# A change to a kernel

A Trainium2 kernel in Tile. Each change is traced through the code before it is run; then its result is given, and at the end why.

## The inputs

From the reference program:

~~~python
D_MODEL = 1024
BATCH = 1
SEQ = 512
DEPTH = 2
CHUNK = 64
HGRN_BLOCK = 16
SB_BLOCK = 128
N_EVEN = (DEPTH + 1) // 2
N_ODD = DEPTH // 2
A_HEADS = 4
A_DK = 128
A_DV = 128
A_QK = A_HEADS * A_DK
A_V = A_HEADS * A_DV
B_HEADS = 4
B_HD = 128
B_WIDTH = B_HEADS * B_HD
P_EVEN = 2 * A_QK + 2 * A_V + 3 * B_WIDTH
MIX_EVEN = A_V + B_WIDTH
C_HEADS = 8
C_DQK = 64
C_DV = 128
C_QK = C_HEADS * C_DQK
C_V = C_HEADS * C_DV
C_CONV = 4
P_ODD = 2 * C_QK + 2 * C_V + 2 * C_HEADS
FFN_DIM = 2816
FFN_CONV = 3
EPS = 1e-6
kernel_name = 'hybrid_hgrn2_stickbreak_mlstm_convglu'
_drawn_inputs = setup_inputs
def setup_inputs(seed: int = 0) -> dict:
    key = jax.random.key(seed)
    ks = jax.random.split(key, 24)
    def nrm(k, shape, scale):
        return jax.random.normal(k, shape, jnp.float32) * scale
    d = D_MODEL
    gate_b = jnp.concatenate([
        nrm(ks[13], (N_ODD, C_HEADS), 0.1),
        jnp.linspace(3.0, 6.0, C_HEADS, dtype=jnp.float32)[None, :] + nrm(ks[14], (N_ODD, C_HEADS), 0.1)], axis=-1)
    return {
        'x': nrm(ks[0], (BATCH, SEQ, d), 1.0),
        'c': nrm(ks[1], (BATCH, d), 1.0),
        'ada_w': nrm(ks[2], (DEPTH, d, 6 * d), 0.5 * d ** -0.5),
        'ada_b': nrm(ks[3], (DEPTH, 6 * d), 0.02),
        'norm_mix_g': 1.0 + nrm(ks[4], (DEPTH, d), 0.02),
        'norm_ffn_g': 1.0 + nrm(ks[5], (DEPTH, d), 0.02),
        'even_w_in': nrm(ks[6], (N_EVEN, d, P_EVEN), d ** -0.5),
        'even_w_out': nrm(ks[7], (N_EVEN, MIX_EVEN, d), MIX_EVEN ** -0.5),
        'hgrn_lb': nrm(ks[8], (N_EVEN, A_QK), 0.5),
        'hgrn_norm_g': 1.0 + nrm(ks[9], (N_EVEN, A_V), 0.02),
        'odd_w_in': nrm(ks[10], (N_ODD, d, P_ODD), d ** -0.5),
        'odd_conv_w': nrm(ks[11], (N_ODD, C_CONV, 2 * C_QK), C_CONV ** -0.5),
        'odd_conv_b': nrm(ks[12], (N_ODD, 2 * C_QK), 0.02),
        'odd_gate_b': gate_b,
        'odd_norm_g': 1.0 + nrm(ks[15], (N_ODD, C_V), 0.02),
        'odd_w_out': nrm(ks[16], (N_ODD, C_V, d), C_V ** -0.5),
        'ffn_w_in': nrm(ks[17], (DEPTH, d, 2 * FFN_DIM), d ** -0.5),
        'ffn_conv_w': nrm(ks[18], (DEPTH, FFN_CONV, FFN_DIM), FFN_CONV ** -0.5),
        'ffn_conv_b': nrm(ks[19], (DEPTH, FFN_DIM), 0.02),
        'ffn_w_out': nrm(ks[20], (DEPTH, FFN_DIM, d), FFN_DIM ** -0.5),
        'final_g': 1.0 + nrm(ks[21], (d,), 0.02),
    }
def setup_inputs(seed=0):
    import zlib
    import numpy as np
    out = dict(_drawn_inputs(seed))
    spreads = {}
    factors = {'norm_mix_g': 6.407,
     'norm_ffn_g': 6.259,
     'hgrn_norm_g': 8.0,
     'odd_conv_b': 64.0,
     'odd_norm_g': 200.0,
     'ffn_conv_b': 8.0,
     'final_g': 20.989}
    for name, (base, spread) in spreads.items():
        noise = np.random.default_rng([zlib.crc32(name.encode()), seed]).standard_normal(out[name].shape)
        drawn = base * np.exp(spread * noise) if base else spread * noise
        out[name] = jnp.asarray(drawn.astype(out[name].dtype))
    for name, factor in factors.items():
        out[name] = (out[name] * factor).astype(out[name].dtype)
    return out
~~~

## The kernel

This version passes the check below. Parts that the changes do not touch are left out, as marked.

~~~python
from contextlib import ExitStack, nullcontext
import concourse.bass as bass
import concourse.tile as tile
from concourse import mybir
from concourse.masks import make_identity
from concourse._compat import with_exitstack
F32 = mybir.dt.float32
F32R = mybir.dt.float32r
U8 = mybir.dt.uint8
AF = mybir.ActivationFunctionType
ALU = mybir.AluOpType
P = 128
D = 1024
T = 512
KD = D // P
NCH = T // P
F = 2816
NF = F // P
# ... lines 19 to 27 left out
                  ("fconv_w", 132), ("fconv_b", 44), ("gate_b", 1)):
    PAR[_name] = _n
    _n += _w
NPAR = _n
@with_exitstack
# ... lines 33 to 44 stand in the diff
    uid = [0]
    def nm(s):
        uid[0] += 1
        return f"{s}_{uid[0]}"
    def wt(name, shape=None, dt=F32):
        t = work.tile([P, 520], dt, tag="w", name=nm(name))
        if shape is None:
            return t[:, 0:T]
        n = 1
        for d in shape[1:]:
            n *= d
        t = t[:shape[0], 0:n]
        return t if len(shape) == 2 else t.rearrange("p (a b) -> p a b", a=shape[1])
    def ps_acc():
        return acc.tile([P, T], F32, tag="acc", name=nm("acc"))
    def ps_mx():
        return mxp.tile([P, T], F32, tag="mx", name=nm("mx"))
    def drain(gen, hooks=None):
        for i, _ in enumerate(gen):
            if hooks and i in hooks:
                hooks[i]()
# ... lines 66 to 95 left out
    def ada_chunk(layer, cb):
        a = wt("adaacc")
        before = ada_open[:]
        del ada_open[:]
        for k2 in range(4):
# ... lines 101 to 103 left out
            for i2 in range(2):
# ... lines 105 to 107 left out
                else:
                    nc.vector.scalar_tensor_tensor(a, r[:, i2, :], cs[:, k:k + 1], a, op0=ALU.mult, op1=ALU.add)
            if k2 == 3 and before:
                ada_open.extend(before)
                ada_close()
            yield 0
        ada_open.append((layer, cb, a))
    ada_open = []
    def ada_close():
        while ada_open:
            layer, cb, a = ada_open.pop(0)
            ps = ps_mx()
            for j in range(4):
                nc.tensor.transpose(ps[:, j * P:(j + 1) * P], a[:, j * P:(j + 1) * P], ident)
            o = layer * 48 + cb * 4
            nc.vector.tensor_reduce(mod[:, o:o + 4], ps.rearrange("p (j r) -> p j r", j=4), mybir.AxisListType.X,
                                    ALU.add)
            nc.vector.tensor_add(mod[:, o:o + 4], mod[:, o:o + 4], pc("ada_b", o, 4))
    def ada_many(layer, chunks):
        for cb in chunks:
            yield from ada_chunk(layer, cb)
    def modc(layer, part, j):
        o = layer * 48 + part * 8 + j
        return mod[:, o:o + 1]
    def make_affine(layer, which, j0=0, n=KD):
        g = pc("mix_g" if which == 0 else "ffn_g", layer * 8 + j0, n)
# ... lines 134 to 153 stand in the diff
        nc.vector.tensor_copy(hi, src)
        nc.vector.tensor_sub(lo, src, hi.bitcast(F32))
        return hi, lo
    def mm3(out, ah, al, bh, bl, start, stop):
        nc.tensor.matmul(out, ah, bh, start=start, stop=False)
# ... lines 159 to 165 stand in the diff
                ts = slice(hf * 256, hf * 256 + 256)
# ... lines 167 to 174 stand in the diff
            return
        for s in range(tiles):
# ... lines 177 to 197 stand in the diff
        def __init__(self, t0, n, split=False):
            self.t0, self.n, self.count, self.split = t0, n, 0, split
            self.sl = slice(t0, t0 + n)
        def add(self, j):
            s = small.tile([P, 256], F32, tag="sq", name=nm("sq"))[:, :self.n]
            nc.scalar.activation(s, x[j][:, self.sl], AF.Square)
            self.count += 1
            if self.count == 1:
                self.acc = small.tile([P, 256], F32, tag="sqa", name=nm("sqa"), bufs=2)[:, :self.n]
                self.first = s
            elif self.count == 2:
                nc.gpsimd.tensor_add(self.acc, self.first, s)
            elif self.count < KD or not self.split:
# ... lines 211 to 215 left out
        def rstd(self):
            return rstd_of(self.ps, self.n // P)
    def ssq_of(parts, nt):
        ps = ps_mx()
        with behind():
            for t in range(nt):
                for i, s in enumerate(parts):
# ... lines 223 to 225 left out
    def rstd_of(ps, nt):
        v = small.tile([P, NCH], F32, tag="nv", name=nm("nv"))[:, :nt]
        nc.scalar.activation(v, ps[:, 0:nt], AF.Identity, bias=eps_t, scale=1.0 / D)
        r = small.tile([P, NCH], F32, tag="nr", name=nm("nr"))[:, :nt]
        nc.gpsimd.tensor_tensor(r, v, mhalf[:, :nt], op=ALU.pow)
        rb = ps_mx()
        with behind():
            for t in range(nt):
                nc.tensor.transpose(rb[:, t * P:(t + 1) * P], r[:, t:t + 1].to_broadcast([P, P]), ident)
        return rb[:, :nt * P]
    class Handoff:
        last = False
# ... lines 238 to 243 stand in the diff
                make_affine(self.layer, self.which)
# ... lines 245 to 265 stand in the diff
    def halves_out(w, row0, kn, acts, layer, which, hand, i0, i1, ksplit=None):
        cols = 512 if kn <= 4 else 256
        nb = cols // P
        n = D // cols
        held = {}
        hooks = hand.hooks(0, i0, i1)
        for hf in range(2):
            st = hand.st[hf] = Stat(hf * 256, 256, hand.last and hf == 1)
            done = 0
# ... lines 275 to 281 stand in the diff
                    ranges = [range(ksplit), range(ksplit, kn)]
                for ks_ in ranges:
                    for s in range(nb):
                        if pss[s] is None:
                            pss[s] = ps_acc()[:, :256]
# ... lines 287 to 294 stand in the diff
                        j = cb * nb + s
                        x_update(ps, layer, which, j, st.sl)
                        st.add(j)
                        if hf == 1 and done in hooks:
                            hooks[done]()
# ... lines 300 to 311 stand in the diff
        ssq = small.tile([P, NCH], F32, tag="hs", name=nm("hs"))
        for t in range(NCH):
            junk = small.tile([P, P], F32, tag="junk", name=nm("junk"), bufs=2)
            if scales is None:
                nc.scalar.activation(junk, ops_list[t], AF.Square, accum_out=ssq[:, t:t + 1])
            else:
                nc.scalar.activation(junk, ops_list[t], AF.Square, scale=scales[:, t:t + 1], accum_out=ssq[:, t:t + 1])
        r = small.tile([P, NCH], F32, tag="hr", name=nm("hr"))
        nc.gpsimd.tensor_scalar(r, ssq, P * EPS, None, op0=ALU.add)
        nc.gpsimd.tensor_tensor(r, r, mhalf, op=ALU.pow)
        return r
    def weave(chains, cover, width=2):
# ... lines 324 to 326 left out
        while active or pending:
            while len(active) < width and pending and pending[0][0]():
                active.append(pending.pop(0)[1]())
# ... lines 330 to 335 left out
            while n > 0 and not done:
# ... lines 337 to 342 left out
    def hgrn_head(hd, q, Q, f, k, va, sgs, out):
        ST = wt("ST", [P, NCH, P])
        dps = ps_mx()
        for c in range(NCH):
            s = slice(c * P, (c + 1) * P)
# ... lines 348 to 351 left out
        pb = f
        for l in range(LEVELS):
            m = 1 << l
            nb = P // (2 * m)
            lps = ps_mx()
            for c in range(NCH):
                s = slice(c * P, (c + 1) * P)
                qu = Q[:, s].rearrange("p (b two m) -> p b two m", two=2, m=m)[:, :, 1, :]
                nc.tensor.matmul(lps[:, c * 64:(c + 1) * 64].rearrange("p (b m) -> p b m", m=m), k[:, s], qu,
                                 start=True, stop=True)
            pv = pb[:, 0:T // m].rearrange("p (b two) -> p b two", two=2)
            nbt = nb * NCH
            Qv = Q.rearrange("p (b two m) -> p b two m", two=2, m=m)
# ... lines 365 to 371 stand in the diff
                ST.rearrange("p c (b two m) -> p (c b) two m", two=2, m=m)[:, :, 1, :],
                masks[:, l, :].rearrange("p (b m) -> p b m", m=m),
                lps[:, 0:256].rearrange("p (b m) -> p b m", m=m))
            yield HG_STEP
        off = wt("off", [P, 2, P])
        offb = wt("offb", [P, 2, 256])
        p7 = ps_mx()
# ... lines 379 to 381 left out
        for i in range(2):
            nc.vector.tensor_scalar_mul(Q[:, (2 * i + 1) * P:(2 * i + 2) * P], Q[:, (2 * i + 1) * P:(2 * i + 2) * P],
                                        pb[:, 2 * i:2 * i + 1])
            nc.vector.tensor_scalar_mul(k[:, 2 * i * P:(2 * i + 1) * P], k[:, 2 * i * P:(2 * i + 1) * P],
                                        pb[:, 2 * i + 1:2 * i + 2])
        nc.scalar.copy(off, p7[:, 0:256].rearrange("p (a t) -> p a t", a=2))
        yield HG_STEP
        p8 = ps_mx()
# ... lines 390 to 392 left out
        nc.scalar.copy(offb, p8.rearrange("p (a t) -> p a t", a=2))
        yield HG_STEP
        ops = ps_mx()
        hs = slice(hd * P, (hd + 1) * P)
        for c in range(NCH):
            terms = [(ST[:, c, :], c)]
            if c % 2 == 1:
                terms.append((off[:, c // 2, :], c - 1))
# ... lines 401 to 420 left out
    def sb_head(hd, q, k, vb, out):
        sc = float(P) ** -0.5
        AT = [wt("AT") for _ in range(NCH)]
        for qb in range(NCH):
# ... lines 425 to 445 left out
            for kb in range(qb + 1):
                nc.scalar.copy(AT[kb][:, qb * P:(qb + 1) * P], tps[:, kb * P:(kb + 1) * P])
            yield SB_STEP // 2
        ops = ps_mx()
        hs = slice(hd * P, (hd + 1) * P)
        with behind():
            for kb in range(NCH):
                nc.tensor.matmul(ops[:, kb * P:], vb[kb][:, hs], AT[kb][:, kb * P:], start=(kb == 0), stop=(kb == NCH - 1),
                                 skip_group_check=True)
        hi = wt("obh", dt=F32R)
        lo = wt("obl", dt=F32R)
        nc.scalar.copy(hi, ops)
        nc.vector.tensor_sub(lo, ops, hi.bitcast(F32))
        out[4 + hd] = (hi, lo)
        yield 1
    def even_layer():
        w = even_w_in[0]
        h = [None] * KD
        va, vb = [None] * NCH, [None] * NCH
        qs, ks, ff, kk, qa, Qa = ([None] * 4 for _ in range(6))
        o = [None] * 8
        last_keep = [None]
        def keep(dst, i0, name):
            def sink(s, ps):
                dst[i0 + s] = wt(name)
                nc.scalar.copy(dst[i0 + s], ps)
                last_keep[0] = nc.cur_bb.bb.instructions[-1]
# ... lines 473 to 480 stand in the diff
            for k2 in range(4):
                r = adap.tile([P, 2, 2, 256], F32, tag="ada", name=nm("adaraw"))
                for part, c0 in ((0, D), (1, 0)):
                    nc.sync.dma_start(r[:, :, part, :], ada_w[0, k2 * 256:(k2 + 1) * 256, c0 + q * 256:c0 + (q + 1) * 256]
                                      .rearrange("(k p) c -> p k c", p=P))
                for i2 in range(2):
# ... lines 487 to 489 left out
                    elif k == 0:
                        nc.scalar.activation(a, r[:, 0], AF.Copy, scale=cs[:, 0:1])
                    else:
                        nc.vector.scalar_tensor_tensor(a, r[:, i2], cs[:, k:k + 1], a, op0=ALU.mult, op1=ALU.add)
        def conditioned(q):
            a = aq[q]
            ps = ps_mx()
            for j in range(4):
                nc.tensor.matmul(ps[:, j:j + 1], a[:, j // 2, (j % 2) * P:(j % 2 + 1) * P], ones1, start=True, stop=True)
            nc.vector.tensor_add(mod[:, 8 + 2 * q:10 + 2 * q], ps[:, 0:2], pc("ada_b", 8 + 2 * q, 2))
            nc.vector.tensor_add(mod[:, 2 * q:2 * q + 2], ps[:, 2:4], pc("ada_b", 2 * q, 2))
# ... lines 501 to 518 stand in the diff
            nc.scalar.activation(sq, x[j], AF.Square)
            if xx is None:
                xx = sq
            else:
                nc.vector.tensor_add(xx, xx, sq)
        conditioning(0)
        rb = rstd_of(ssq_of((xx,), NCH), NCH)
        vps = [ps_acc() for _ in range(NCH)]
        kps = [ps_mx() for _ in range(2)]
# ... lines 528 to 541 left out
        for t in range(NCH):
            keep(vb, 0, "vb")(t, vps[t])
        for t in range(2):
            keep(ks, 0, "kb")(t, kps[t])
# ... lines 546 to 586 left out
        nc.vector.tensor_scalar(oml, lb, -1.0, 1.0, op0=ALU.mult, op1=ALU.add)
        def cover():
            yield from fm_piece(w, 2048, h, keep(qs, 0, "qb"))
            yield from fm_piece(w, 2816, h, keep(ks, 2, "kb"))
            yield from fm_piece(w, 2304, h, keep(qs, 2, "qb"))
            yield from tm_block(w, 1024, h, keep(va, 0, "va"))
            yield from fm_piece(w, 512, h, f_sink(0))
            yield from fm_piece(w, 0, h, q_sink(0))
            yield from ada_many(0, (4,))
            yield from fm_piece(w, 1536, h, g_sink(0))
            yield from ada_many(0, (5,))
            yield from fm_piece(w, 768, h, f_sink(2))
            yield from ada_many(0, (6,))
            yield from fm_piece(w, 256, h, q_sink(2))
            yield from ada_many(0, (7,))
            yield from fm_piece(w, 1792, h, g_sink(2))
            yield from ada_many(0, (8, 9))
            yield from partial_out(even_w_out[0], 512, 4, o[4:], 0, 0)
        cov = cover()
        chains = [(lambda i=i: qs[i] is not None and ks[i] is not None,
                   lambda i=i: sb_head(i, qs[i], ks[i], vb, o)) for i in range(NHB)]
        chains += [(lambda i=i: qa[i] is not None,
                    lambda i=i: hgrn_head(i, qa[i], Qa[i], ff[i], kk[i], va, sgs, o)) for i in range(NHA)]
        weave(chains, cov)
        drain(cov)
        ada_close()
        return o
# ... lines 614 to 630 stand in the diff
        fg = wt("fg", [H, T])
        o = PAR["gate_b"]
        e = wt("e", [H, T])
        for gt, p0 in ((fg, 32), (ig, 0)):
            nc.scalar.activation(gt, gps[p0:p0 + H, :], AF.Identity, bias=par[p0:p0 + H, o:o + 1])
            nc.scalar.copy(e, gps[64 + p0:64 + p0 + H, :])
# ... lines 637 to 640 left out
        nc.vector.scalar_tensor_tensor(fg, fg, 0.0, e, op0=ALU.min, op1=ALU.subtract)
        b = wt("b", [H, T])
        rmask = wt("rmask", [H, T])
        nc.gpsimd.memset(rmask, 1.0)
        nc.gpsimd.memset(rmask[:, 0:T:P], 0.0)
        nc.vector.tensor_tensor_scan(b, rmask, fg, 0.0, op0=ALU.mult, op1=ALU.add)
        A = [wt("A", [H, T]) for _ in range(NCH)]
        base = wt("base", [H, T])
        nc.vector.tensor_sub(base, ig, b)
        M = wt("M", [H, T])
        prev = 0.0
        for ct in range(NCH):
            cs_ = slice(ct * P, (ct + 1) * P)
            nc.vector.tensor_tensor_scan(M[:, cs_], base[:, cs_], base[:, cs_], prev, op0=ALU.max, op1=ALU.max)
            end = b[:, (ct + 1) * P - 1:(ct + 1) * P]
            if ct + 1 < NCH:
                mp = small.tile([H, 1], F32, tag="mp", name=nm("mp"))
                nc.vector.tensor_add(mp, M[:, (ct + 1) * P - 1:(ct + 1) * P], end)
                prev = mp
                src = base if ct == 0 else A[ct]
# ... lines 661 to 666 left out
    def gate_cols(rows):
# ... lines 668 to 678 left out
        with behind():
            for ct in range(NCH):
                for kb in range(ct + 1):
                    src = base if kb == ct else A[ct]
# ... lines 683 to 689 left out
        cols = const.tile([P, 144], F32, name="gcols")
# ... lines 691 to 694 left out
    def mlstm_head(hd, qk, va, gates, finish, before=None, pause=0):
# ... lines 696 to 699 left out
        cols, aidx, mo, eo = gates
# ... lines 701 to 714 left out
        for kb in range(NCH):
# ... lines 716 to 718 left out
            bs = slice(kb * P, (kb + 1) * P)
# ... lines 720 to 769 left out
    def odd_layer(hand):
# ... lines 771 to 782 left out
        def conv_sink(i0):
            def sink(s, ps):
# ... lines 785 to 787 left out
                for tap in range(3):
                    sh = 3 - tap
# ... lines 790 to 793 left out
        def silu(j):
# ... lines 795 to 797 left out
            src = cvs[j]
            parts = []
            low = wt("kl", dt=F32R) if j >= 4 else None
            for i in range(2):
                own, oth = slice(i * 64, i * 64 + 64), slice(64 - i * 64, 128 - i * 64)
                st = wt("stk", dt=F32R)
# ... lines 804 to 818 left out
        def finish(j, yT):
            if sig[j] is None and ogs[j] is not None:
                open_gates(range(j - j % 2, j - j % 2 + 2))
            if sig[j] is None:
                ys[j] = wt("yT")
                nc.scalar.copy(ys[j], yT)
                return
            nc.vector.scalar_tensor_tensor(sig[j], yT, gains[:, 4 + j:5 + j], sig[j], op0=ALU.mult, op1=ALU.mult)
            o[j] = split_act(sig[j], "oc")
        def open_gates(js):
            for j in js:
                if sig[j] is not None:
# ... lines 831 to 833 left out
            for j in js:
                if ys[j] is not None and o[j] is None:
                    finish(j, ys[j])
        drain(tm_block(w, 1024, h, v_sink(0)), hand.hooks(1, 8, 12))
        rows = odd_gates(h)
        drain(fm_piece(w, 0, h, conv_sink(0)))
        gates = []
        drain(fm_piece(w, 512, h, conv_sink(4)), {6: lambda: gates.extend(gate_cols(rows))})
        def silus(*js):
            for j in js:
                silu(j)
        silus(0, 4)
# ... lines 846 to 857 stand in the diff
        def ready(i):
            need = [cvs[i // 2], cvs[4 + i // 2], va[3][i // 4]]
            if i == 3:
                need += [cvs[2], cvs[6]]
            elif i > 3:
                need += cvs + ogs[:4] + [ys[3] if o[3] is None else o[3]]
            return all(n is not None for n in need)
        chains = [(lambda i=i: ready(i),
                   lambda i=i: mlstm_head(i, qk, va, gates, finish, befores.get(i), 4 if i < 2 else 0)) for i in range(NHC)]
        weave(chains, cov)
# ... lines 868 to 878 stand in the diff
                    ada_close()
        def act_a(fi, aps):
            c0t = wt("cv")
            o = layer * 66
            nc.scalar.activation(c0t, aps, AF.Identity, bias=pc("fconv_b", layer * 22 + fi),
                                 scale=pc("fconv_w", o + 44 + fi))
            nc.vector.scalar_tensor_tensor(c0t[:, 1:], aps[:, :T - 1], pc("fconv_w", o + 22 + fi),
                                           c0t[:, 1:], op0=ALU.mult, op1=ALU.add)
            nc.vector.scalar_tensor_tensor(c0t[:, 2:], aps[:, :T - 2], pc("fconv_w", o + fi),
                                           c0t[:, 2:], op0=ALU.mult, op1=ALU.add)
            return c0t
# ... lines 890 to 899 stand in the diff
                for s in range(2):
# ... lines 901 to 951 stand in the diff
    hand = Handoff(1, 1)
    drain(halves_out(odd_w_out[0], 512, 4, o[4:], 1, 0, hand, 1, 3, ksplit=3))
    class Final(Handoff):
        last = True
        def ssq(self, hf):
            self.st[hf].ssq()
        def mod(self, hf):
            st = self.st[hf]
            rb = st.rstd()
            for j0, j1 in ((0, 1), (1, 3), (3, 5), (5, 7), (7, 8)):
                t1 = wt("fin", [P, j1 - j0, st.n])
                for j in range(j0, j1):
                    nc.vector.scalar_tensor_tensor(t1[:, j - j0, :], x[j][:, st.sl], pc("final_g", j), rb,
                                                   op0=ALU.mult, op1=ALU.mult)
                nc.sync.dma_start(outT[j0 * P:j1 * P, st.sl].rearrange("(a p) t -> p a t", p=P), t1)
    fin = Final(0, 0)
    ffn(1, hand, ada_many(1, (10, 11)), fin)
    fin.ssq(1)
    fin.mod(1)
def kernel(**inputs):
# ... lines 972 to 974 left out
    from concourse import mybir as _mybir
    from concourse.bass_utils import run_bass_kernel_spmd as _run
    a = {k: _np.asarray(v) for k, v in inputs.items()}
    def cols(v):
        return _np.ascontiguousarray(v.reshape(-1, P).T)
# ... lines 980 to 1001 left out
    args = [nc.dram_tensor(k, v.shape, _mybir.dt.from_np(v.dtype), kind="ExternalInput").ap() for k, v in arrays.items()]
    args.append(nc.dram_tensor("outT", (D, T), _mybir.dt.float32, kind="ExternalOutput").ap())
# ... lines 1004 to 1007 left out
~~~

## The check

Each version is built for the chip and then run in the instruction-level simulator with its race detector on. The run must end, and the outputs must be finite and agree with the reference within bounds. A version can fail by a data race, a semaphore race, a deadlock, NaN or inf, wrong values, a read of memory that it has not written, or a refusal by the build. The simulator fills memory that was never written with NaN and refuses most reads of bytes that still belong to an earlier tile. Tile gives a tile its slot at its first write; tiles of one tag take their slots in the order in which the code first writes them, while other ready work may be reordered; a deadlock over slots is found when the kernel is built.

## Change 1, to the kernel above

~~~diff
--- before.py
+++ after.py
@@ -33,12 +33,11 @@
 def trunk(ctx: ExitStack, tc: tile.TileContext, xT, par_d, masks_d, ada_w, even_w_in, even_w_out,
           odd_w_in, odd_w_out, ffn_w_in, ffn_w_out, outT):
     nc = tc.nc
-    NW, NR, NS, NA = 45, 2, 3, 3
+    NW, NR, NA = 72, 6, 2
     const = ctx.enter_context(tc.tile_pool(name="const", bufs=1))
     work = ctx.enter_context(tc.tile_pool(name="work", bufs=NW))
     rawp = ctx.enter_context(tc.tile_pool(name="rawp", bufs=NR))
     adap = ctx.enter_context(tc.tile_pool(name="adap", bufs=NA))
-    wsp = ctx.enter_context(tc.tile_pool(name="wsp", bufs=NS))
     small = ctx.enter_context(tc.tile_pool(name="small", bufs=4))
     acc = ctx.enter_context(tc.tile_pool(name="acc", bufs=4, space=bass.MemoryType.PSUM))
     mxp = ctx.enter_context(tc.tile_pool(name="mxp", bufs=4, space=bass.MemoryType.PSUM))
@@ -134,20 +133,50 @@
         o = layer * 48 + (1 if which == 0 else 4) * 8 + j0
         i = layer * 2 + which
         nc.vector.scalar_tensor_tensor(affA[:, i, j0:j0 + n], mod[:, o:o + n], 1.0, g, op0=ALU.add, op1=ALU.mult)
-    def load_split(srcs, kn, cols, name="w", pool_lo=False):
-        n = kn * cols
-        raw = rawp.tile([P, 2048], F32, tag="raw", name=nm(name + "raw"))[:, :n]
-        hi = wsp.tile([P, 2048], F32R, tag="wh", name=nm(name + "h"))[:, :n]
-        lo = wsp.tile([P, 2048], F32R, tag="wl", name=nm(name + "l"))[:, :n]
+    class Weights:
+        def __init__(self, ku, cw, pieces):
+            self.ku, self.cw, self.pieces = ku, cw, pieces
+        def get(self, k, cl):
+            hi, lo = self.pieces[k // self.ku]
+            o = k % self.ku * self.cw
+            cl = slice(o + cl.start, o + cl.stop)
+            return hi[:, cl], lo[:, cl]
+    def load_raw(srcs, kn, cols, name):
+        raw = rawp.tile([P, 1024], F32, tag="raw", name=nm(name + "raw"))[:, :kn * cols]
         r3 = raw.rearrange("p (k c) -> p k c", k=kn)
         o = 0
         for src in srcs:
             wd = src.shape[1]
             nc.sync.dma_start(r3[:, :, o:o + wd], src.rearrange("(k p) c -> p k c", p=P))
             o += wd
-        nc.scalar.copy(hi, raw)
-        (nc.gpsimd if pool_lo else nc.vector).tensor_sub(lo, raw, hi.bitcast(F32))
-        return hi.rearrange("p (k c) -> p k c", k=kn), lo.rearrange("p (k c) -> p k c", k=kn)
+        return raw
+    def split_w(src, name, view=None, pool_lo=False):
+        hi = wt(name + "h", dt=F32R)[:, :512]
+        lo = wt(name + "l", dt=F32R)[:, :512]
+        n = 1
+        for d in src.shape[1:]:
+            n *= d
+        h, l = hi[:, :n], lo[:, :n]
+        if len(src.shape) == 3:
+            h, l = (t.rearrange("p (k c) -> p k c", k=src.shape[1]) for t in (h, l))
+        nc.scalar.copy(h, src)
+        (nc.gpsimd if pool_lo else nc.vector).tensor_sub(l, src, h.bitcast(F32))
+        return hi, lo
+    def load_raws(srcs, kn, cols, name):
+        kr = 1024 // cols
+        return [load_raw([src[k0 * P:min(k0 + kr, kn) * P, :] for src in srcs], min(kr, kn - k0), cols, name)
+                for k0 in range(0, kn, kr)]
+    def load_split(srcs, kn, cols, name="w", pool_lo=False, raws=None):
+        kr = 1024 // cols
+        ku = min(512 // cols, kn)
+        pieces = []
+        for i, k0 in enumerate(range(0, kn, kr)):
+            k1 = min(k0 + kr, kn)
+            raw = raws[i] if raws else load_raws([src[k0 * P:k1 * P, :] for src in srcs], k1 - k0, cols, name)[0]
+            for u in range(0, k1 - k0, ku):
+                n = min(ku, k1 - k0 - u)
+                pieces.append(split_w(raw[:, u * cols:(u + n) * cols], name, pool_lo=pool_lo))
+        return Weights(ku, cols, pieces)
     def split_act(src, name):
         hi = wt(name + "h", dt=F32R)
         lo = wt(name + "l", dt=F32R)
@@ -159,7 +188,7 @@
         nc.tensor.matmul(out, ah, bl, start=False, stop=False)
         nc.tensor.matmul(out, al, bh, start=False, stop=stop)
     def fm_piece(w, c0, h, sink, tiles=2, halves=False):
-        wh, wl = load_split([w[:, c0:c0 + tiles * P]], KD, tiles * P)
+        wp = load_split([w[:, c0:c0 + tiles * P]], KD, tiles * P)
         pss = [ps_acc() for _ in range(tiles)] if halves else None
         if halves:
             for hf in range(2):
@@ -167,8 +196,7 @@
                 for s in range(tiles):
                     sl = slice(s * P, (s + 1) * P)
                     for k in range(KD):
-                        mm3(pss[s][:, ts], wh[:, k, sl], wl[:, k, sl], h[k][0][:, ts], h[k][1][:, ts],
-                            k == 0, k == KD - 1)
+                        mm3(pss[s][:, ts], *wp.get(k, sl), h[k][0][:, ts], h[k][1][:, ts], k == 0, k == KD - 1)
                         yield 1
             for s in range(tiles):
                 sink(s, pss[s])
@@ -177,21 +205,20 @@
             ps = ps_acc()
             sl = slice(s * P, (s + 1) * P)
             for k in range(KD):
-                mm3(ps, wh[:, k, sl], wl[:, k, sl], h[k][0], h[k][1], k == 0, k == KD - 1)
+                mm3(ps, *wp.get(k, sl), h[k][0], h[k][1], k == 0, k == KD - 1)
                 yield 1
             sink(s, ps)
     def tm_block(w, c0, h, sink):
-        a = load_split([w[0:512, c0:c0 + 512]], 4, 512)
-        b = load_split([w[512:1024, c0:c0 + 512]], 4, 512)
+        wp = load_split([w[:, c0:c0 + 512]], KD, 512)
         for t in range(NCH):
             ps = ps_acc()
             ts = slice(t * P, (t + 1) * P)
             for k in range(KD):
-                wh, wl = a if k < 4 else b
+                wh, wl = wp.get(k, slice(0, 512))
                 ah, al = h[k]
-                nc.tensor.matmul(ps, ah[:, ts], wh[:, k % 4, :], start=(k == 0), stop=False)
-                nc.tensor.matmul(ps, ah[:, ts], wl[:, k % 4, :], start=False, stop=False)
-                nc.tensor.matmul(ps, al[:, ts], wh[:, k % 4, :], start=False, stop=(k == KD - 1))
+                nc.tensor.matmul(ps, ah[:, ts], wh, start=(k == 0), stop=False)
+                nc.tensor.matmul(ps, ah[:, ts], wl, start=False, stop=False)
+                nc.tensor.matmul(ps, al[:, ts], wh, start=False, stop=(k == KD - 1))
                 yield 1
             sink(t, ps)
     class Stat:
@@ -238,6 +265,7 @@
         def __init__(self, layer, which):
             self.layer, self.which = layer, which
             self.h = [None] * KD
+            self.t1s = [None] * KD if which == 1 else None
             self.st = [None, None]
         def ssq(self, hf):
             if hf == 0:
@@ -245,21 +273,32 @@
             self.st[hf].ssq()
         def mod(self, hf):
             st = self.st[hf]
-            modulate(self.layer, self.which, self.h, st.rstd(), st.sl)
+            modulate(self.layer, self.which, self.h, st.rstd(), st.sl, t1s=self.t1s)
         def hooks(self, hf, i0, i1):
             return {i0: lambda: self.ssq(hf), i1: lambda: self.mod(hf)}
-    def modulate(layer, which, h, rb, sl, js=range(KD)):
+    def modulate(layer, which, h, rb, sl, js=range(KD), t1s=None):
         i = layer * 2 + which
+        n = sl.stop - sl.start
         for j in js:
-            if h[j] is None:
-                h[j] = (wt("hh", dt=F32R), wt("hl", dt=F32R))
-            hi, lo = h[j][0][:, sl], h[j][1][:, sl]
-            n = sl.stop - sl.start
-            t1 = small.tile([P, 512], F32, tag="t1", name=nm("t1"), bufs=3)[:, :n]
+            sh = modc(layer, 0 if which == 0 else 3, j)
+            if t1s is None:
+                if h[j] is None:
+                    h[j] = (wt("hh", dt=F32R), wt("hl", dt=F32R))
+                hi, lo = h[j][0][:, sl], h[j][1][:, sl]
+                t1 = wt("t1")[:, :n]
+            else:
+                if h[j] is None:
+                    h[j] = []
+                    t1s[j] = wt("hf")
+                both = wt("hhl", [P, 2, 256], dt=F32R)
+                hi, lo = both[:, 0, :], both[:, 1, :]
+                h[j].append((hi, lo))
+                t1 = t1s[j][:, sl]
             nc.vector.scalar_tensor_tensor(t1, x[j][:, sl], affA[:, i, j:j + 1], rb, op0=ALU.mult, op1=ALU.mult)
-            sh = modc(layer, 0 if which == 0 else 3, j)
             nc.scalar.activation(hi, t1, AF.Identity, bias=sh)
             nc.vector.scalar_tensor_tensor(lo, t1, sh, hi.bitcast(F32), op0=ALU.add, op1=ALU.subtract)
+            if t1s is not None:
+                nc.gpsimd.tensor_scalar(t1, t1, sh, 0.0, op0=ALU.add, op1=ALU.add)
     def x_update(ps, layer, which, j, sl=slice(0, T)):
         g = modc(layer, 2 if which == 0 else 5, j)
         nc.vector.scalar_tensor_tensor(x[j][:, sl], ps, g, x[j][:, sl], op0=ALU.mult, op1=ALU.add)
@@ -275,7 +314,7 @@
             for cb in (range(n) if hf == 0 else reversed(range(n))):
                 if hf == 0 or cb + 3 < n:
                     held[cb] = load_split([w[row0:row0 + kn * P, cb * cols:(cb + 1) * cols]], kn, cols)
-                wh, wl = held[cb]
+                wp = held[cb]
                 pss = [None] * nb
                 ranges = [range(kn)]
                 if hf == 0 and cb == 0 and ksplit:
@@ -287,8 +326,7 @@
                         ps = pss[s]
                         cl = slice(s * P, (s + 1) * P)
                         for k in ks_:
-                            mm3(ps, wh[:, k, cl], wl[:, k, cl], acts[k][0][:, st.sl], acts[k][1][:, st.sl],
-                                k == 0, k == kn - 1)
+                            mm3(ps, *wp.get(k, cl), acts[k][0][:, st.sl], acts[k][1][:, st.sl], k == 0, k == kn - 1)
                             yield 1
                         if ks_[-1] != kn - 1:
                             continue
@@ -300,12 +338,12 @@
                         done += 1
     def partial_out(w, row0, kn, acts, layer, which):
         for cb in range(2):
-            wh, wl = load_split([w[row0:row0 + kn * P, cb * 512:(cb + 1) * 512]], kn, 512)
+            wp = load_split([w[row0:row0 + kn * P, cb * 512:(cb + 1) * 512]], kn, 512)
             for s in range(4):
                 ps = ps_acc()
                 cl = slice(s * P, (s + 1) * P)
                 for k in range(kn):
-                    mm3(ps, wh[:, k, cl], wl[:, k, cl], acts[k][0], acts[k][1], k == 0, k == kn - 1)
+                    mm3(ps, *wp.get(k, cl), acts[k][0], acts[k][1], k == 0, k == kn - 1)
                     yield 1
                 x_update(ps, layer, which, cb * 4 + s)
     def head_rstd(ops_list, scales=None):
@@ -365,7 +403,7 @@
             Kv = k.rearrange("p (b two m) -> p b two m", two=2, m=m)
             nc.vector.tensor_mul(Qv[:, :, 1, :], Qv[:, :, 1, :], pv[:, :, 0:1].to_broadcast([P, nbt, m]))
             nc.gpsimd.tensor_mul(Kv[:, :, 0, :], Kv[:, :, 0, :], pv[:, :, 1:2].to_broadcast([P, nbt, m]))
-            pn = small.tile([P, 256], F32, tag="pb", name=nm("pb"))
+            pn = wt("pb")[:, :256]
             nc.gpsimd.tensor_mul(pn[:, 0:nbt], pv[:, :, 0], pv[:, :, 1])
             pb = pn
             nc.vector.copy_predicated(
@@ -473,8 +511,11 @@
             return sink
         ws = {}
         def w_load(q):
-            rows = slice(q * 256, q * 256 + 256)
-            ws[q] = load_split([w[rows, 3072:3584], w[rows, 2560:2816]], 2, 768, pool_lo=True)
+            rows = [slice(q * 256 + i * P, q * 256 + (i + 1) * P) for i in range(2)]
+            ws[q] = []
+            for r in rows:
+                raw = load_raw([w[r, 3072:3584], w[r, 2560:2816]], 1, 768, "w")
+                ws[q].append((split_w(raw[:, 0:512], "w", pool_lo=True), split_w(raw[:, 512:768], "w", pool_lo=True)))
         aq = {}
         def conditioning(q):
             a = aq[q] = wt("qa", [P, 2, 256])
@@ -501,18 +542,16 @@
             make_affine(0, 0, 2 * q, 2)
             modulate(0, 0, h, rb, slice(0, T), (2 * q, 2 * q + 1))
         def products(q, ps_):
-            wh, wl = ws[q]
             for i in range(6):
                 for kq in range(2):
                     k = 2 * q + kq
                     s0, s1 = (k == 0 and ps_ == 0), (k == KD - 1 and ps_ == 2)
                     act = h[k][1 if ps_ == 1 else 0]
-                    wt_ = wl if ps_ == 2 else wh
+                    wt_ = ws[q][kq][0 if i < 4 else 1][1 if ps_ == 2 else 0]
                     if i < 4:
-                        nc.tensor.matmul(vps[i], act[:, i * P:(i + 1) * P], wt_[:, kq, 0:512], start=s0, stop=s1)
+                        nc.tensor.matmul(vps[i], act[:, i * P:(i + 1) * P], wt_, start=s0, stop=s1)
                     else:
-                        nc.tensor.matmul(kps[i - 4], wt_[:, kq, 512 + (i - 4) * P:512 + (i - 3) * P], act,
-                                         start=s0, stop=s1)
+                        nc.tensor.matmul(kps[i - 4], wt_[:, (i - 4) * P:(i - 3) * P], act, start=s0, stop=s1)
         xx = None
         for j in range(KD):
             sq = wt("sq")
@@ -614,17 +653,19 @@
     def odd_gates(h):
         w = odd_w_in[0]
         graw = small.tile([P, 128], F32, tag="graw", name="graw", bufs=1).rearrange("p (k c) -> p k c", k=KD)
-        gw = wsp.tile([P, 2048], F32R, tag="wh", name="gw")[:, 0:1024].rearrange("p (k c) -> p k c", k=KD)
+        gws = [wt("gw", [P, 4, P], dt=F32R) for _ in range(2)]
         nc.sync.dma_start(graw, w[:, 3072:3088].rearrange("(k p) c -> p k c", p=P))
-        nc.vector.memset(gw.bitcast(F32), 0.0)
-        for o in range(2):
-            hi, lo = (gw[:, :, p0 + o * 32:p0 + o * 32 + 8] for p0 in (0, 64))
-            nc.vector.tensor_copy(hi, graw[:, :, o * 8:o * 8 + 8])
-            nc.vector.tensor_sub(lo, graw[:, :, o * 8:o * 8 + 8], hi.bitcast(F32))
+        for i, gw in enumerate(gws):
+            nc.vector.memset(gw.bitcast(F32), 0.0)
+            for o in range(2):
+                hi, lo = (gw[:, :, p0 + o * 32:p0 + o * 32 + 8] for p0 in (0, 64))
+                gr = graw[:, i * 4:i * 4 + 4, o * 8:o * 8 + 8]
+                nc.vector.tensor_copy(hi, gr)
+                nc.vector.tensor_sub(lo, gr, hi.bitcast(F32))
         gps = ps_acc()
         for part in range(2):
             for k in range(KD):
-                nc.tensor.matmul(gps, gw[:, k, :], h[k][part], start=(part == k == 0),
+                nc.tensor.matmul(gps, gws[k // 4][:, k % 4, :], h[k][part], start=(part == k == 0),
                                  stop=(part == 1 and k == KD - 1))
         H = NHC
         ig = wt("ig", [H, T])
@@ -846,12 +887,18 @@
         befores = {1: lambda: silus(1, 5), 3: lambda: silus(2, 6), 4: lambda: open_gates(range(4)),
                    5: lambda: silus(3, 7)}
         def cover():
+            yield from ada_many(1, (4,))
             yield from fm_piece(w, 2048, h, og_sink(0))
+            yield from ada_many(1, (5,))
             yield from tm_block(w, 1536, h, v_sink(1))
             yield from fm_piece(w, 768, h, conv_sink(6))
+            yield from ada_many(1, (6,))
             yield from fm_piece(w, 256, h, conv_sink(2))
+            yield from ada_many(1, (7,))
             yield from fm_piece(w, 2304, h, og_sink(2))
+            yield from ada_many(1, (8,))
             yield from fm_piece(w, 2560, h, og_sink(4))
+            yield from ada_many(1, (9,))
             yield from fm_piece(w, 2816, h, og_sink(6))
             yield from partial_out(odd_w_out[0], 0, 4, o[:4], 1, 0)
         cov = cover()
@@ -868,11 +915,79 @@
         drain(cov)
         ada_close()
         return o
+    ORDER = ("X1", "X5", "Y1", "Y5", "X6", "Y6", "X2", "X7", "Y2", "Y7", "X3", "X4", "Y3", "Y4")
+    LEAD, FETCH = 6, 16
+    class Seven:
+        def __init__(self, w, c0, bs, name):
+            self.w, self.c0, self.bs, self.name = w, c0, bs, name
+            self.raw = None
+            self.pieces = {}
+            self.ps = {}
+            self.v = [None, None]
+        def fetch(self):
+            if self.raw is None:
+                self.raw = [load_raw([self.w[i * 512:(i + 1) * 512, self.c0:self.c0 + 256]], 4, 256, self.name)
+                            .rearrange("p (k c) -> p k c", k=4) for i in range(2)]
+        def q(self, m, k):
+            return self.raw[k][:, :, m * P:(m + 1) * P]
+        def sum(self, a, b, op):
+            s = wt("ws", [P, 4, P])
+            nc.gpsimd.tensor_tensor(s, a, b, op=op)
+            return s
+        def prep(self, n):
+            self.fetch()
+            if n == 1:
+                src = self.q(0, 0)
+            elif n == 2:
+                src = self.q(0, 1)
+            elif n == 4:
+                src = self.q(1, 1)
+            elif n == 5:
+                src = self.s1 = self.sum(self.q(1, 0), self.q(1, 1), ALU.add)
+            elif n == 6:
+                src = self.s2 = self.sum(self.s1, self.q(0, 0), ALU.subtract)
+            elif n == 7:
+                src = self.sum(self.q(0, 0), self.q(1, 0), ALU.subtract)
+            else:
+                src = self.sum(self.q(0, 1), self.s2, ALU.subtract)
+            self.pieces[n] = split_w(src, self.name)
+        def run(self, n):
+            r = {1: "a", 6: "a", 7: "a", 4: "a", 5: "b", 3: "b", 2: "c"}[n]
+            first = n in (1, 5, 2)
+            if first:
+                self.ps[r] = (ps_mx() if r == "c" else ps_acc())[:, :256]
+            ps = self.ps[r]
+            hi, lo = self.pieces.pop(n)
+            for kk in range(4):
+                ks = slice(kk * P, (kk + 1) * P)
+                bh, bl = self.bs[n][kk]
+                nc.tensor.matmul(ps, hi[:, ks], bh, start=first and kk == 0, stop=False, skip_group_check=True)
+                nc.tensor.matmul(ps, hi[:, ks], bl, start=False, stop=False, skip_group_check=True)
+                nc.tensor.matmul(ps, lo[:, ks], bh, start=False, stop=kk == 3, skip_group_check=True)
+            a = self.ps["a"]
+            if n == 1:
+                self.p = wt("pp", [P, 2, 256])
+                nc.scalar.copy(self.p[:, 0, :], a)
+            elif n == 5:
+                nc.scalar.copy(self.p[:, 1, :], ps)
+            elif n == 6:
+                self.u2 = wt("u2")[:, :256]
+                nc.scalar.copy(self.u2, a)
+            elif n == 2:
+                self.v[0] = wt("v")
+                nc.vector.tensor_add(self.v[0][:, 0:256], ps, self.p[:, 0, :])
+            elif n == 7:
+                self.v[1] = wt("v")
+                nc.vector.tensor_add(self.v[1][:, 256:512], a, self.p[:, 1, :])
+            elif n == 3:
+                nc.vector.tensor_add(self.v[0][:, 256:512], ps, self.u2)
+            else:
+                nc.scalar.copy(self.v[1][:, 0:256], a)
     def ffn(layer, hand, side, out):
         h = hand.h
         w = ffn_w_in[layer]
         wd = ffn_w_out[layer]
-        groups = ((0, 8), (8, 8), (16, 6))
+        groups = ((0, 6), (6, 6), (12, 6), (18, 4))
         def take(n):
             for _ in range(n):
                 if next(side, None) is None:
@@ -890,10 +1005,11 @@
         def act_g(c0t, gps):
             nc.scalar.activation(c0t, c0t, AF.Gelu_apprx_tanh)
             nc.vector.tensor_mul(c0t, c0t, gps)
-            return split_act(c0t, "act")
-        def mms(ps, wt_, sl, ts):
-            for k in range(KD):
-                mm3(ps[:, ts], wt_[0][:, k, sl], wt_[1][:, k, sl], h[k][0][:, ts], h[k][1][:, ts], k == 0, k == KD - 1)
+            hi = wt("acth", dt=F32R)
+            lo = wt("actl", dt=F32R)
+            nc.scalar.copy(hi, c0t)
+            nc.vector.tensor_sub(lo, c0t, hi.bitcast(F32))
+            return hi, lo
         def first_half(pss, wa, wg):
             for hf in range(2):
                 ts = slice(hf * 256, hf * 256 + 256)
@@ -901,51 +1017,88 @@
                     sl = slice(s * P, (s + 1) * P)
                     for ps, wt_ in ((pss[s][0], wa), (pss[s][1], wg)):
                         for k in range(KD):
-                            mm3(ps[:, ts], wt_[0][:, k, sl], wt_[1][:, k, sl], h[k][0][:, ts], h[k][1][:, ts],
-                                k == 0, k == KD - 1)
+                            mm3(ps[:, ts], *wt_.get(k, sl), *h[k][hf], k == 0, k == KD - 1)
                             yield 1
-        full = slice(0, T)
-        for gi, (f0, fn) in enumerate(groups):
-            acts = []
-            for fp in range(fn // 2):
-                c0 = (f0 + 2 * fp) * P
-                wa = load_split([w[:, c0:c0 + 256]], 8, 256, "wa")
-                wg = load_split([w[:, F + c0:F + c0 + 256]], 8, 256, "wg")
-                if gi == 0 and fp == 0:
-                    pss = [(ps_acc(), ps_acc()) for _ in range(2)]
-                    drain(first_half(pss, wa, wg), hand.hooks(1, 6, 15))
-                    for s in range(2):
-                        acts.append(act_g(act_a(f0 + s, pss[s][0]), pss[s][1]))
-                else:
-                    for s in range(2):
-                        sl = slice(s * P, (s + 1) * P)
-                        aps = ps_acc()
-                        mms(aps, wa, sl, full)
-                        c0t = act_a(f0 + 2 * fp + s, aps)
-                        gps = ps_acc()
-                        mms(gps, wg, sl, full)
-                        acts.append(act_g(c0t, gps))
-                take((5, 3)[layer])
-            if gi < 2:
-                for cb in range(4):
-                    wo = load_split([wd[f0 * P:(f0 + fn) * P, cb * 256:(cb + 1) * 256]], fn, 256, "wd")
+        wa = load_split([w[:, 0:256]], 8, 256, "wa")
+        wg = load_split([w[:, F:F + 256]], 8, 256, "wg")
+        pss = [(ps_acc(), ps_acc()) for _ in range(2)]
+        drain(first_half(pss, wa, wg), hand.hooks(1, 6, 15))
+        acts = [act_g(act_a(s, pss[s][0]), pss[s][1]) for s in range(2)]
+        bs = {n: [] for n in range(1, 8)}
+        for kk in range(4):
+            f0, f1 = hand.t1s[kk], hand.t1s[kk + 4]
+            b11, b12, b21, b22 = f0[:, 0:256], f0[:, 256:512], f1[:, 0:256], f1[:, 256:512]
+            u = wt("tu", [P, 2, 256])
+            v = wt("tv", [P, 2, 256])
+            nc.vector.tensor_sub(u[:, 0, :], b12, b11)
+            nc.vector.tensor_sub(v[:, 0, :], b22, b12)
+            nc.vector.tensor_sub(u[:, 1, :], b22, u[:, 0, :])
+            nc.vector.tensor_sub(v[:, 1, :], b21, u[:, 1, :])
+            for t, ns in ((u, (5, 6)), (v, (7, 4))):
+                hi = wt("th", [P, 2, 256], dt=F32R)
+                lo = wt("tl", [P, 2, 256], dt=F32R)
+                nc.scalar.copy(hi, t)
+                nc.vector.tensor_sub(lo, t, hi.bitcast(F32))
+                for i, n in enumerate(ns):
+                    bs[n].append((hi[:, i, :], lo[:, i, :]))
+            bs[1].append(h[kk][0])
+            bs[2].append(h[kk + 4][0])
+            bs[3].append(h[kk + 4][1])
+        jobs = []
+        acts_of = {0: acts}
+        def set_jobs(fi):
+            blocks = {"X": Seven(w, fi * P, bs, "wa"), "Y": Seven(w, F + fi * P, bs, "wg")}
+            def post(gi):
+                take(6 if fi < 6 else 2)
+                for s in range(2):
+                    acts_of.setdefault(gi, []).append(act_g(act_a(fi + s, blocks["X"].v[s]), blocks["Y"].v[s]))
+            gi = min(fi // 6, 3)
+            for i, name in enumerate(ORDER):
+                b, n = blocks[name[0]], int(name[1])
+                jobs.append((b.fetch if i < 4 else None, lambda b=b, n=n: b.prep(n), lambda b=b, n=n: b.run(n),
+                             (lambda gi=gi: post(gi)) if i == len(ORDER) - 1 else None))
+        def out_jobs(gi):
+            f0, fn = groups[gi]
+            for cb in range(4):
+                st = {}
+                def fetch(cb=cb, st=st):
+                    st["raw"] = load_raws([wd[f0 * P:(f0 + fn) * P, cb * 256:(cb + 1) * 256]], fn, 256, "wd")
+                def prep(st=st):
+                    st["w"] = load_split(None, fn, 256, "wd", raws=st["raw"])
+                def run(cb=cb, st=st):
                     for s in range(2):
                         sl = slice(s * P, (s + 1) * P)
                         ps = ps_mx()
                         for k in range(fn):
-                            mm3(ps, wo[0][:, k, sl], wo[1][:, k, sl], acts[k][0], acts[k][1], k == 0, k == fn - 1)
+                            mm3(ps, *st["w"].get(k, sl), *acts_of[gi][k], k == 0, k == fn - 1)
                         x_update(ps, layer, 1, cb * 2 + s)
-            else:
-                drain(side)
-                ada_close()
-                drain(halves_out(wd, f0 * P, fn, acts, layer, 1, out, 0, 2))
+                jobs.append((fetch, prep, run, None))
+        for fi in range(2, NF, 2):
+            set_jobs(fi)
+            if fi in (4, 10, 16):
+                out_jobs(fi // 6)
+        nf = npr = 0
+        for j, (_, _, run, post) in enumerate(jobs):
+            while nf < min(j + FETCH, len(jobs)):
+                if jobs[nf][0]:
+                    jobs[nf][0]()
+                nf += 1
+            while npr < min(j + LEAD, len(jobs)):
+                jobs[npr][1]()
+                npr += 1
+            run()
+            if post:
+                post()
+        drain(side)
+        ada_close()
+        drain(halves_out(wd, 18 * P, 4, acts_of[3], layer, 1, out, 0, 2))
     HG_STEP, SB_STEP, ML_STEP, HG_T, SB_T, ML_T, ML_A = 2, 2, 3, 5, 2, 3, 4
     o = even_layer()
     hand = Handoff(0, 1)
     drain(halves_out(even_w_out[0], 0, 4, o[:4], 0, 0, hand, 2, 3))
     def side0():
         yield from ada_many(0, (10, 11))
-        yield from ada_many(1, range(10))
+        yield from ada_many(1, range(4))
     nxt = Handoff(1, 0)
     ffn(0, hand, side0(), nxt)
     o = odd_layer(nxt)
~~~

### Trace

1. The diff hunk by hunk.
- Pools: `NW` 45→72, `NR` 2→6 with raw tiles 2048→1024 wide, `NA` 3→2, and `wsp` goes.
- Weights: `Weights`, `load_raw`, `split_w`, `load_raws` and a new `load_split`. hi/lo pieces of 512 columns now come from tag "w".
- `fm_piece`, `tm_block`, `halves_out`, `partial_out` read through `wp.get`.
- `Handoff.t1s` and `modulate`: for `which == 1`, one `hhl` tile per (j, half) plus an fp32 `hf` tile per j. `t1` and `pb` move from `small` to `work`.
- `w_load`/`products`: per-row pieces. `odd_gates`: two `gw` tiles.
- `odd_layer`'s cover takes ada chunks 4–9, and `side0` keeps 0–3.
- FFN: `Seven` (a seven-product block scheme), job list, groups of 6, 6, 6, 4.

2. Space. A work tile is 520·4 = 2080 B. Before: 45·2080 + 2·8192 + 3·4096 + 3·2·8192 = 171424. After: 72·2080 + 6·4096 + 2·4096 = 182528. Tag `t1` (3·2048) and `pb` (4·1024) leave `small`, 10240 B less, giving 172288. Growth is 864 B. The `const` total is partly left out, so the full sum cannot be formed; growth this small raises no finding.

3. Weight indexing. For kn=8, cols=256: kr=4, ku=2, pieces at k=0,2,4,6. `get(7, sl)` picks pieces[3], offset 256. For kn=8, cols=512: kr=2, ku=1, eight pieces, k=7 gives pieces[7], offset 0. For kn=6, cols=256: k0=0 gives two pieces and k0=4 one; k=5 gives pieces[2], offset 256. For kn=4, cols=512: four pieces. In `w_load`, the 256-column piece fills only the first half of its tile, and `products` reads `(i - 4) * P` to 256 at most. No unwritten column is read.

4. The algebra of `Seven`. `q(m,k)` is the block with output half m and contraction half k, so A11=q(0,0), A12=q(0,1), A21=q(1,0), A22=q(1,1). The prepped operands are S1=A21+A22, S2=S1−A11, S3=A11−A21 (n=7), S4=A12−S2 (n=3). The moving side has u0=B12−B11, u1=B22−u0, v0=B22−B12, v1=B21−u1.
- Products: P1=A11·B11, P2=A12·B21, P3=S4·B22, P5=S1·u0, P6=S2·u1, P7=S3·v0, and n=4 is A22·v1.
- `v[0][:, 0:256]` = P2+P1 = C11.
- `v[0][:, 256:512]` = bank b (P5+P3) + u2 (P1+P6). Expanding gives A11·B12 + A12·B22, which is C12.
- `v[1][:, 256:512]` = P1+P6+P7+P5 = C22, read at n=7 before n=4 is added.
- `v[1][:, 0:256]` = P1+P6+P7+A22·v1 = C21, because v1 already carries the minus sign.
`bs[1]`, `bs[2]`, `bs[3]` are `h[kk][0]`, `h[kk+4][0]`, `h[kk+4][1]`, matching B11, B21, B22. The algebra is right.

5. Is each intermediate available in ORDER? X runs 1,5,6,2,7,3,4. `p[:,0]` is written at 1, `p[:,1]` at 5, used at 2 and 7; `u2` is written at 6, used at 3. Preps use the same order, so s1 (5) precedes s2 (6), which precedes 3. Y has the same order.

6. PSUM accumulation. Bank a is started only by n=1, kk=0; products 6, 7, 4 use `start=False` after an earlier `stop`. The Trainium skill's PSUM page says the last-matmul flag has no effect on the bits and that a synchronised mid-group read is allowed, so addition goes on. Xa, Xb, Ya, Yb take four acc slots and each has its own bank; c comes from mx. PE against ACT/DVE accesses of one tile are ordered by Tile. The next set's Xa waits only for an earlier read.

7. Does fp32 `hf` hold the modulated value? t1 = x·A·rstd; hi and lo read it, then `nc.gpsimd.tensor_scalar(t1, t1, sh, 0.0, ...)` adds the shift. Its operands are SBUF only, so GpSimd can access them. The tracked WAR puts it after both reads, and `bs` reads it afterwards. The second half is written by hook 15 of `first_half`, whose hf=0 part has 32 yields, so `h[k][1]` exists before hf=1. Closed.

8. Work slots in the FFN, the tight place. After `bs`, held tiles are th/tl 4·2·2=16 and `hhl` 12, total 28. `LEAD` 6 means that six preps are outstanding. Around out0 (jobs 28–31, six tiles each), with 8 act tiles and at most 2 adaacc tiles (base 38):
- job 24 (X3): pieces 8+12, X u2/v0/v1 3, Y 3: 64.
- job 25 (X4): 6+18, temporaries 5: 67.
- job 26 (Y3): 4+24, temporaries 5: 71.
- job 27 (Y4): 2+24+2, four v: 70.
Then `post` frees v tiles as it makes acts, leaving 28+12+24+2 plus ada. Job 28 preps X5: s1, hi, lo make 28+12+24+4+1 = 69, plus ada 1 in group 0 or 2 in group 1: 71. All fit 72.

9. Is the ada count at most 2? A new `a` comes while the previous chunk is open, and `ada_close` runs at k2==3. So two is the maximum, as step 8 took.

10. Other phases against 72. The passing code fitted 45 plus weights elsewhere. A `tm_block` adds 16, two held `halves_out` blocks 16, three `w_load` groups at most 24 (the old `NS`). 45+24 plus one t1 is 70; in odd, 45+16 plus two adaacc is 63. At the FFN's start: h 16, hf 8, wa/wg 16. `bs` time: 8+12+4+2+16. None exceeds.

11. Raw slots: a set holds 4 of 6 until its X4/Y4 preps. Fetches run 16 ahead, but a waiting DMA needs only earlier preps, and preps consume raws in fetch order, so no cycle forms.

12. Is the gate there when out0 updates x? Two posts of `take(6)` make 12 nexts: chunk 10 (4), 11 (4), chunk 0 of layer 1 (4). At the twelfth, k2==3 closes chunk 11, before job 28. In layer 1 eight yields exhaust the side, and the exhausted branch calls `ada_close()`. Chunks 0–3 fill layer 1's columns 0–15, the shift and scale for `nxt`, closed at the latest by `drain(side); ada_close()`. In odd, chunks 4 and 5 (gate) close during 5 and 6, before `partial_out`; 6–9 close by the `ada_close()` after `drain(cov)`, before `Handoff(1, 1)` is built.

13. Smaller places. `pn` holds 256 columns; level m writes 256/m, the next reads the same number. `gws` are zeroed, then filled by `graw` slices i·4 to i·4+4 and read as `gws[k // 4][:, k % 4]`. `halves_out` with kn=4 has n=2, nb=4: four acc tiles. `blocks` and `fi` are bound per `set_jobs` call, `cb`, `st`, `b`, `n` by defaults. Vector adds take one PSUM operand each.

14. Numerics: both factors are split hi+lo with only lo·lo dropped, so the block scheme magnifies a rounding of fp32 order a few times. The bound is not printed, but this should hold.

15. Weighing. No fault was found. The riskiest new access is the shared tag "w" at jobs 26 and 74, with 71 of 72 slots, closed by `LEAD, FETCH = 6, 16` with `NW` 72. Remaining doubt lies in that slot margin, total SBUF space and the accuracy margin. The forecast is a pass.

Verdict before the run: it passes the check (chance of passing: 82 in 100).

### Result

The version passed the check. It also gave the right result on a Trainium2 chip.

## Why change 1 passed

A near version read memory that it had not written, or went out of bounds:

~~~text
RuntimeError: Attempt to read data for sbuf tensor mod_112 (id: 22) accessed memory that's uninitialized
~~~

From that version to this one:

~~~diff
--- before.py
+++ after.py
@@ -1050,5 +1050,5 @@
             blocks = {"X": Seven(w, fi * P, bs, "wa"), "Y": Seven(w, F + fi * P, bs, "wg")}
             def post(gi):
-                take(5 if fi < 8 else 2)
+                take(6 if fi < 6 else 2)
                 for s in range(2):
                     acts_of.setdefault(gi, []).append(act_g(act_a(fi + s, blocks["X"].v[s]), blocks["Y"].v[s]))
~~~

The easiest place to break is the gate read in the first `out_jobs(0)`. `x_update` with `which == 1` reads `modc(layer, 5, j)`, columns 40 to 47; ada chunk 10 fills 40–43 and chunk 11 fills 44–47. A chunk's four yields only accumulate. `mod` is written by `ada_close()`, which runs at `k2 == 3` of the following chunk. `side0` yields chunks 10, 11 and then layer 1's chunk 0, so chunk 11 closes at the twelfth `next`.

Before those jobs only the posts of `fi` 2 and 4 have run. `take(6 if fi < 6 else 2)` gives 6 + 6 = 12, exactly enough. The near version's `take(5 if fi < 8 else 2)` gives 10: chunk 10 is closed (at the eighth), chunk 11 is not, and block `cb` 2 reads column 44 unwritten. That fits the message on `mod_112`; the column is likely, since the message names none. Layer 1 does not show it: its side has 8 yields, so the ninth `next` returns `None` and closes, even with 10.

The rule comes from the code's own count. The uninitialised read is the message's.

The trace in hindsight. Step 12 decided it: its "12 nexts" recounts as 6 + 6, and the twelfth closes chunk 11 ahead of the first gate read. Step 11 is loose, without effect on its conclusion: a block's `raw[0]` is last read by its prep of 7, so two of the set's four raw tiles are free before the preps of X4 and Y4. Step 15 named the slot margin as riskiest, while the near version failed at the count of step 12, which has no spare. The slot counts recount: 71 at job 26 and at job 74. Step 10 used the old buffer count for the weight groups where the calls of `w_load` are left out, and step 14 guessed at an unprinted bound. The pass settles the doubts over slots, space and accuracy in the check; the separate chip run also gave the right result.

To carry over. When deferred work is advanced by a fixed number of generator steps and outputs are written only when a later item finishes, count the steps up to the first reader, including the extra item that triggers the write.
